# A change to a kernel

A Trainium2 kernel in raw Bass. Each change is traced through the code before it is run; then its result is given, and at the end why.

## The inputs

From the reference program:

~~~python
D_MODEL = 2048
BATCH = 1
SEQ = 256
DEPTH = 1
N_DN_HEADS = 8
DN_HEAD_DIM = 128
DN_WIDTH = N_DN_HEADS * DN_HEAD_DIM
N_FOURIER_GROUPS = 8
FOURIER_GROUP_DIM = 128
FOURIER_WIDTH = N_FOURIER_GROUPS * FOURIER_GROUP_DIM
CONV_WIDTH = 5
CHUNK = 64
D_FF = 4 * D_MODEL
N_BRANCHES = 2
EPS = 1e-6
SPLIT_SIZES = (DN_WIDTH, DN_WIDTH, DN_WIDTH, DN_WIDTH, FOURIER_WIDTH, 4 * N_DN_HEADS, N_BRANCHES * D_MODEL)
IN_WIDTH = int(sum(SPLIT_SIZES))
SPLIT_POINTS = tuple(int(s) for s in np.cumsum(SPLIT_SIZES)[:-1])
N_MEM = 256
BRANCH_W = 1024
N_BRANCH = 3
CHUNK_2 = 128
SG_GROUPS = 8
SG_GROUP_W = BRANCH_W // SG_GROUPS
SSM_GROUP_W = 16
SSM_GROUPS = BRANCH_W // SSM_GROUP_W
SSM_STATE = 64
XA_HEADS = 4
XA_HEAD_DIM = BRANCH_W // XA_HEADS
N_IN = 7 * BRANCH_W + N_BRANCH * D_MODEL
DT_MIN = 1e-3
DT_MAX = 1e-1
EIG_CLIP = 1e-4
_drawn_inputs = setup_inputs
def setup_inputs(seed=0):
    out = dict(first_inputs(seed))
    for name, value in second_inputs(seed + 1).items():
        if name != "x":
            out[name + "_2"] = value
    return out
def setup_inputs(seed=0):
    import zlib
    import numpy as np
    out = dict(_drawn_inputs(seed))
    spreads = {}
    factors = {'g_mix': 3.306,
     'g_dn_head': 6.559,
     'mem_norm_g_2': 8.0,
     'sg_ln_g_2': 30.955,
     'sg_ln_b_2': 200.0,
     'ssm_a_re_2': 64.0,
     'ssm_a_im_2': 24.024,
     'ssm_log_dt_2': 27.656,
     'ssm_b_re_2': 33.912,
     'ssm_b_im_2': 34.272,
     'ssm_c_re_2': 32.52,
     'ssm_c_im_2': 34.688,
     'glu_w_2': 25.193,
     'glu_b_2': 200.0,
     'g_mlp': 8.0,
     'sg_b_2': 5.139,
     'ssm_d_2': 3.3}
    for name, (base, spread) in spreads.items():
        noise = np.random.default_rng([zlib.crc32(name.encode()), seed]).standard_normal(out[name].shape)
        drawn = base * np.exp(spread * noise) if base else spread * noise
        out[name] = __import__('jax').numpy.asarray(drawn.astype(out[name].dtype))
    for name, factor in factors.items():
        out[name] = (out[name] * factor).astype(out[name].dtype)
    return out
~~~

## The kernel

This version passes the check below. Parts that the changes do not touch are left out, as marked.

~~~python
from contextlib import ExitStack
import numpy as np
import concourse.bass as bass
from concourse import mybir
F32 = mybir.dt.float32
F32R = mybir.dt.float32r
ALU = mybir.AluOpType
ACT = mybir.ActivationFunctionType
AX = mybir.AxisListType
P = 128
T = 256
NT = T // P
D = 2048
KD = D // P
W = 1024
KW = W // P
HD = 128
NW = 512
# ... lines 19 to 30 left out
    add = lambda name, n0, n1, units, by: c.extend((name, n, units, by) for n in range(n0, n1))
    add("w_f", 0, 2, 4, "act")
    for half in (0, 1):
# ... lines 34 to 87 left out
def mask_constants():
# ... lines 89 to 93 left out
    half = slice(0, 64)
# ... lines 95 to 103 left out
    cs = np.concatenate([np.cos(a), np.sin(a)], 1) / np.sqrt(T)
    d = np.arange(P)
    b = 2 * np.pi * np.outer(d, d) / P
    dft = np.concatenate([cs.reshape(NT, P, 2 * T)[0], cs.reshape(NT, P, 2 * T)[1],
                          np.cos(b) / np.sqrt(P), -np.sin(b) / np.sqrt(P)], 1)
    return out, dft.astype(np.float32)
def delta_steps(half):
    s = [("conv_in", half, 2, 0), ("conv_in", half, 2, 1), ("key_rows", half), ("pause",), ("conv_back", half, 2)]
    s += [("gram", half), ("decay", half), ("pause",), ("turn", half)]
# ... lines 113 to 119 stand in the diff
    s = {}
    put_at = lambda place, *step: s.setdefault(place, []).append(step)
    put = lambda slot, *step: put_at(2 * slot + 1, *step)
    f = end("w_f", 1)
    for part in range(4):
# ... lines 125 to 128 left out
    for half in (0, 1):
# ... lines 130 to 134 left out
        at = end("w_v", half)
# ... lines 136 to 143 left out
    at = 2 * end("w_gate_a", 3) - 1
    for part, place in enumerate((0, 2, 4, 6)):
# ... lines 146 to 179 left out
    for part in range(2, 11):
# ... lines 181 to 187 left out
        for part, place in enumerate((0, 2, 3, 5)):
# ... lines 189 to 191 left out
    for part in range(3):
# ... lines 193 to 224 left out
class Side:
    def __init__(self, key, eng, sems, old, new):
        self.key, self.eng, self.sems, self.old, self.new = key, eng, sems, old, new
        self.count, self.it, self.per = 0, None, None
    def done(self, *names):
        self.count += 1
        for n in names:
            self.new[n] = (self.key, self.count)
        return 1
    def _in_loop(self, key, value):
        return value if self.it is None else value + self.it * self.per[key]
    def engine_of(self, name):
        return self.old[name][0] if self.old else "act"
    def at(self, *names):
        marks = [self.old[n] if self.old else ("act", 1) for n in names]
        assert len({key for key, _ in marks}) == 1, names
        return self._in_loop(marks[0][0], max(value for _, value in marks))
    def here(self):
        assert self.count > 0
        return self._in_loop(self.key, self.count)
KB = 1024
def build(nc, t_in, out, old, new):
    with ExitStack() as ctx:
        sem = lambda n: ctx.enter_context(nc.semaphore(n))
# ... lines 249 to 251 left out
        def at(name, off, shape, dt=F32):
            return nc.alloc_sbuf_tensor_at(name, shape, dt, offset=base + off)
        def take(name, shape, dt=F32):
            n = int(np.prod(shape[1:])) * (2 if dt == mybir.dt.bfloat16 else 4)
            off = top[0]
            top[0] += -(-n // 64) * 64
            return at(name, off, shape, dt)
# ... lines 259 to 265 left out
        for i in range(2):
            b_hi.append(take(f"b{i}_hi", [P, KW, T], F32R))
            b_lo.append(take(f"b{i}_lo", [P, KW, T], F32R))
        small = take("small", [P, NSMALL - 896])
        levels = take("levels", [P, 896], mybir.dt.bfloat16)
# ... lines 271 to 276 stand in the diff
        for name, w in SMALL:
            if name == "level":
# ... lines 279 to 284 left out
        def region(name, kb, shape, dt=F32):
            assert dr + kb * KB + int(np.prod(shape[1:])) * 4 <= 52984 * 4, name
            return at(name, dr + kb * KB, shape, dt)
        qT = region("qT", 0, [P, 4, T])
        kT = region("kT", 4, [P, 4, T])
# ... lines 290 to 296 stand in the diff
        f_rows = region("f_rows", 48, [P, NT, W])
        work_c = region("work_c", 48, [P, 4, NW])
# ... lines 299 to 312 left out
        heads = region("heads", 24, [P, NT, 8, HD])
# ... lines 314 to 353 left out
        banks = ctx.enter_context(nc.psum_tensor("banks", [P, 4, NW], F32))
        spilled = nc.dram_tensor("spilled", [len(SPILLS), NT, P, NW], F32).ap()
        act_done, dve_done, pool_done, pe_done = (sem(f"{e}_done") for e in ("act", "dve", "pool", "pe"))
        done = {"act": act_done, "dve": dve_done, "pool": pool_done, "pe": pe_done}
# ... lines 358 to 369 left out
        e_gc = lambda t, d, half: slice(64 + t * 16 + d * 8 + 4 * half, 68 + t * 16 + d * 8 + 4 * half)
        e_kd = lambda t, d, half: slice(96 + t * 16 + d * 8 + 4 * half, 100 + t * 16 + d * 8 + 4 * half)
        e_gl = lambda c, d, half: slice(128 + c * 16 + d * 8 + 4 * half, 132 + c * 16 + d * 8 + 4 * half)
        bt = lambda t, d, half: slice(t * 16 + d * 8 + 4 * half, t * 16 + d * 8 + 4 * half + 4)
        def wide(ap, m):
            return ap.unsqueeze(2).broadcast_to([ap.shape[0], ap.shape[1], m])
        def many(ap, n):
            return ap.unsqueeze(1).broadcast_to([ap.shape[0], n, ap.shape[1]])
        def four(ap):
            return ap.rearrange("p (h c) -> p h c", h=4)
        def flat(ap):
            return ap.rearrange("p a b -> p (a b)")
        BANK_OF = old["bank"] if old else {}
        bank_of = lambda tag, j: banks[:, BANK_OF.get((tag, j), 0), :]
        prod_y = lambda ct: ts[:, ct % 2, 0:T]
# ... lines 385 to 393 stand in the diff
        by_head = lambda mask: mask.unsqueeze(2).broadcast_to([P, 2, 4, 64])
        bank = lambda i: banks[:, i, :]
# ... lines 396 to 399 left out
        def rows_src(rows, t, kt):
            return lambda q: rows[:, t, (kt + q) * P:(kt + q + 1) * P]
        def wide_jobs(rows, dst, mode, gains=None, ts_=range(NT), kts=KD):
# ... lines 403 to 643 left out
        def _(act):
# ... lines 645 to 682 left out
            def heads_in(j):
                act.wait_ge(pe_used, A_FREE["heads"])
                job("heads", j)
            def root(tag, c, n):
                act.wait_ge(dve_done, me.at(tag + ".inv"))
                act.activation(st_[:, c:c + n], st_[:, c:c + n], ACT.Sqrt)\
                    .then_inc(act_done, me.done(tag + ".rinv"))
# ... lines 690 to 779 left out
            def conv_norm(half, x):
                act.wait_ge(dve_done, me.at(f"conv{half}{x}.inv"))
                act.activation(flat(squares[:, :, :]), flat(squares[:, :, :]), ACT.Sqrt,
                    scale=1.0 / HD if x == 0 else 1.0)\
# ... lines 784 to 789 left out
            def decay(half):
                for t in range(NT):
                    act.wait_ge(pe_done, me.at(f"decay{half}{t}.D"))
                    if half:
                        act.wait_ge(pool_done, me.at(f"solT0{t}"))
                    act.activation(per_chunk(t)[EXP], bank_of(f"decay{half}{t}", 0), ACT.Exp)\
                        .then_inc(act_done, me.done(f"decay{half}{t}.E"))
            def turn(half):
                for t in range(NT):
                    act.wait_ge(pe_done, me.at(f"turn{half}{t}.M"))
                    act.activation(per_chunk(t)[MATT], bank_of(f"turnM{half}{t}", 0), ACT.Copy)\
                        .then_inc(act_done, me.done(f"turn{half}{t}.MT"))
                for t in range(NT):
                    act.wait_ge(pe_done, me.at(f"turn{half}{t}.Q"))
                    act.activation(flat(qkT[:, t]), bank_of(f"turnQ{half}{t}", 0), ACT.Copy)\
                        .then_inc(act_done, me.done(f"turn{half}{t}.QT"))
            def solve_y(half, n):
                for t in range(NT):
                    act.wait_ge(pe_done, me.at(f"solve{half}{t}{n}.Y"))
                    if n == 1:
# ... lines 810 to 821 stand in the diff
                    act.wait_ge(act_done, me.at("pre.hi"))
                    act.activation(T_(0), cols["log_dt"], ACT.Exp).then_inc(act_done, me.done("ssm.dt"))
                if part == 1:
                    act.wait_ge(dve_done, me.at("ssm.ab"))
                    act.activation(T_(4), T_(1), ACT.Exp).then_inc(act_done, me.done())
                    act.activation(T_(5), T_(1), ACT.Tanh, scale=0.5).then_inc(act_done, me.done())
                    act.activation(T_(6), T_(3), ACT.Sin).then_inc(act_done, me.done())
                    act.activation(T_(7), T_(3), ACT.Sin, scale=0.5).then_inc(act_done, me.done("ssm.sin"))
# ... lines 830 to 846 left out
            def turned(tag, dst, scale):
                for j in range(4):
                    t, q = j // 2, j % 2
                    act.wait_ge(pe_done, me.at(f"{tag}.{j}.T"))
                    act.activation(dst[:, 4 * q:4 * q + 4, t * P:(t + 1) * P], four(bank_of(tag, j)), ACT.Copy,
                        scale=scale)\
# ... lines 853 to 865 left out
            def xa_out(h):
                act.wait_ge(pe_done, me.at(f"xa{h}.O"))
                act.activation(flat(xqT[:, 2 * h:2 * h + 2, :]), bank_of("xo_", h), ACT.Copy)\
                    .then_inc(act_done, me.done(f"xa{h}.out"))
            def glu_rest():
                act.wait_ge(dve_emptied, emptied(INDEX[("glu_w", 1)], "dve"))
                act.activation(flat(glu[:, :, :]), flat(glu[:, :, :]), ACT.Sigmoid)\
# ... lines 873 to 879 stand in the diff
                     "merge_in": lambda n: rows_in("merge", n), "mem_in": lambda t, n: job(f"mem{t}", n),
                     "x_root": lambda: root("x", RMS["x"], NT), "mlp_root": lambda: root("mlp", RMS["mlp"], NT),
                     "mem_root": lambda t: root(f"mem{t}", RMS["mem"] + t, 1),
                     "final_root": lambda: root("final", RMS["final"], NT),
                     "pre_root": lambda: root("pre", RMS["pre"], NT),
# ... lines 885 to 904 left out
            root("out", RMS["out"], NT)
        @block.gpsimd
        def _(pool):
            me = Side("pool", pool, done, old, new)
            def pads(half):
                if half == 0:
                    pool.wait_ge(act_done, me.at("levels"))
# ... lines 912 to 918 stand in the diff
                pool.wait_ge(pe_done, me.at("fourier8.out"))
                pool.wait_ge(act_done, me.at("fourier7.P"))
                pool.memset(o_rows[:, :, 4 * half:4 * half + 4, :], 0.0).then_inc(pool_done, me.done(f"o_zero{half}"))
            def gram(half):
                pool.wait_ge(dve_done, me.at("decays.g", f"key{half}.1.0", f"conv{half}2.sum"))
                if half == 1:
                    pool.wait_ge(pe_done, me.at("scan0.3.out.PE"))
                    pool.wait_ge(dve_done, me.at("scan0.3.out.DVE"))
                for t in range(NT):
                    w = pairs(per_chunk(t)[SUM])
                    for d in range(2):
                        pool.tensor_tensor(w[:, d], many(upto[:, d], 4), wide(g_log[:, bt(t, d, half)], 64), ALU.mult)\
                            .then_inc(pool_done, me.done(f"gram{half}{t}.R"))
            def decay(half):
# ... lines 933 to 935 left out
                pool.tensor_tensor(pairs(e), pairs(e), by_head(upto[:, 1:3]), ALU.mult).then_inc(pool_done, me.done())
                pool.wait_ge(pool_done, me.here())
                for d in range(2):
                    pool.tensor_tensor(pairs(b)[:, d], pairs(e)[:, d], wide(beta[:, bt(t, d, half)], 64), ALU.mult)\
                        .then_inc(pool_done, me.done(f"decay{half}{t}.Eb"))
            def turn(half):
                for t in range(NT):
                    pool.wait_ge(act_done, me.at(f"turn{half}{t}.MT"))
                    pool.wait_ge(pe_done, me.at(f"decay{half}{t}.D"))
                    pool.tensor_tensor(pairs(per_chunk(t)[SUM]), pairs(per_chunk(t)[MATT]), by_head(level[:, 1]), ALU.mult)\
                        .then_inc(pool_done, me.done(f"solve{half}{t}1.Mt"))
            def solve_x(half, n):
                for t in range(NT):
                    if n < len(LEVELS) - 1:
                        pool.wait_ge(pe_done, me.at(f"solve{half}{t}{n}.Y"))
                        pool.tensor_tensor(pairs(per_chunk(t)[SUM]), pairs(per_chunk(t)[MATT]), by_head(level[:, n + 1]),
                                           ALU.mult).then_inc(pool_done, me.done(f"solve{half}{t}{n + 1}.Mt"))
                    else:
                        pool.wait_ge(dve_done, me.at(f"solve{half}{t}{n}.XT"))
                        for d in range(2):
# ... lines 956 to 961 stand in the diff
                    for d in range(2):
                        c, t, rs = chunk_of(st, d)
                        pool.tensor_tensor(state[:, d], state[:, d], wide(sc[:, e_gl(c, d, half)], HD), ALU.mult)\
                            .then_inc(pool_done, me.done(f"scan{half}.{st}.decayed{d}"))
            def ssm(i, part):
# ... lines 967 to 969 left out
                if i >= 2:
                    pool.wait_ge(dve_done, me.at(f"ssm{i - 2}.DVE"))
# ... lines 972 to 977 left out
                pool.wait_ge(pool_done, me.here())
# ... lines 979 to 1016 left out
        def _(dve):
# ... lines 1018 to 1048 left out
            def heads_in(j):
# ... lines 1050 to 1105 left out
            def pre_root():
# ... lines 1107 to 1109 left out
                dve.tensor_tensor(st_[:, c:c + NT], st_[:, c:c + NT], st_[:, f:f + NT], ALU.mult)\
                    .then_inc(dve_done, me.done("pre.scale"))
            def empty(i):
# ... lines 1113 to 1118 left out
                cs = slice(n * NW, (n + 1) * NW)
                for t in range(NT):
                    src = acc[:, i % 2, t, :]
                    if name in ("w_fourier", "w_dn_up"):
                        k = n + (4 if name == "w_dn_up" else 0)
                        if t == 0:
                            dve.wait_ge(loaded[f"gate{k % 2}"], 16 * (k // 2 + 1))
# ... lines 1126 to 1132 stand in the diff
                            dve.wait_ge(loaded["x2"], 16)
                        ins = dve.tensor_tensor(x_rows[:, t, cs], x_rows[:, t, cs], src, ALU.add)
                    elif name == "glu_w":
                        if n == 0 and t == 0:
                            dve.wait_ge(loaded["glu_b"], 16)
                        ins = dve.tensor_tensor(glu[:, t, cs], src, glu_b[:, cs], ALU.add)
# ... lines 1139 to 1168 left out
                        dve.scalar_tensor_tensor(xa[:, 16 * t:16 * t + 16], bank_of("sc", 0)[:, 32 * t + 16:32 * t + 32],
                                                 rms("x", t), cols["dt_bias"], ALU.mult, ALU.add)\
# ... lines 1171 to 1188 left out
            def conv_in(half, x, part):
# ... lines 1190 to 1197 left out
                for j in range(5):
                    for hd in (2 * part, 2 * part + 1):
# ... lines 1200 to 1202 left out
                        if j == 0:
                            dve.tensor_scalar(convT[:, hd, :], u, w, None, ALU.mult).then_inc(dve_done, me.done())
                        else:
                            dve.wait_ge(dve_done, me.count - 1)
                            dve.scalar_tensor_tensor(convT[:, hd, :], u, w, convT[:, hd, :], ALU.mult, ALU.add)\
                                .then_inc(dve_done, me.done(f"conv{half}{x}.sum"))
            def conv_norm(half, x):
                sq = flat(squares[:, :, :])
                for b in range(2):
                    dve.wait_ge(pe_done, me.at(f"norm{half}{x}.S{b}"))
# ... lines 1213 to 1217 left out
                if half == 1:
                    dve.wait_ge(pe_done, me.at("scan0.3.out.PE"))
                dst = qT if x == 0 else kT
                dve.tensor_tensor(flat(dst[:, :, :]), flat(convT[:, :, :]), sq, ALU.mult)\
# ... lines 1222 to 1227 stand in the diff
                        dve.tensor_tensor(k_dec[:, d, t], four(bank_of(f"key{half}", t)),
                            wide(sc[:, e_kd(t, d, half)], HD), ALU.mult)\
                            .then_inc(dve_done, me.done(f"key{half}.{t}.{d}"))
            def decay(half):
                t = 0
                e, b = per_chunk(t)[EXP], per_chunk(t)[INV]
                dve.wait_ge(act_done, me.at(f"decay{half}{t}.E"))
                dve.wait_ge(dve_done, me.here())
                dve.tensor_tensor(pairs(e), pairs(e), by_head(upto[:, 1:3]), ALU.mult).then_inc(dve_done, me.done())
# ... lines 1237 to 1241 left out
                for t in range(NT):
                    w = per_chunk(t)
                    dve.wait_ge(pe_done, me.at(f"gram{half}{t}"))
                    if t == 1:
                        dve.wait_ge(pool_done, me.at(f"decay{half}{t}.Eb"))
# ... lines 1247 to 1251 left out
            def turn(half):
                dve.wait_ge(dve_done, me.here())
                for t in range(NT):
# ... lines 1255 to 1257 left out
                    dve.wait_ge(act_done, me.at(f"turn{half}{t}.MT"))
# ... lines 1259 to 1261 left out
                for t in range(NT):
                    w = per_chunk(t)
                    dve.tensor_tensor(eight(w[INV]), many(cols["unit"], 8), eight(w[INV]), ALU.subtract)\
                        .then_inc(dve_done, me.done(f"turn{half}{t}.X"))
                    dve.tensor_tensor(eight(w[EXP]), many(cols["unit"], 8), eight(w[EXP]), ALU.subtract)\
                        .then_inc(dve_done, me.done(f"turn{half}{t}.XT"))
            def solve_x(half, n):
                dve.wait_ge(dve_done, me.here())
                for t in range(NT):
                    w = per_chunk(t)
                    dve.wait_ge(pe_done, me.at(f"solve{half}{t}{n}.Z"))
                    dve.tensor_tensor(w[EXP], w[EXP], bank_of(f"solveT{half}{t}{n}", 0), ALU.subtract)\
                        .then_inc(dve_done, me.done(f"solve{half}{t}{n}.XT"))
# ... lines 1275 to 1318 stand in the diff
                if part == 0:
                    dve.wait_ge(pe_done, me.at("scan1.3.out.PE"))
                    dve.tensor_tensor(rows(heads), rows(o_rows), rows(o_rows), ALU.mult).then_inc(dve_done, me.done())
                if part == 1:
                    dve.tensor_reduce(st_[:, 64:80], rows(heads), AX.X, ALU.add).then_inc(dve_done, me.done())
                    dve.wait_ge(dve_done, me.here())
                    dve.tensor_scalar(st_[:, 64:80], st_[:, 64:80], 1.0 / HD, EPS, ALU.mult, ALU.add)\
                        .then_inc(dve_done, me.done())
                    dve.wait_ge(dve_done, me.here())
                    dve.reciprocal(st_[:, 64:80], st_[:, 64:80]).then_inc(dve_done, me.done("heads.inv"))
                if part == 2:
                    dve.wait_ge(act_done, me.at("heads.rinv"))
# ... lines 1331 to 1336 left out
            def ssm_small(part):
# ... lines 1338 to 1418 left out
                if part == 2:
# ... lines 1420 to 1434 left out
                    for u in range(2):
                        rs, cs = slice(64 * u, 64 * u + 64), slice(16 * u, 16 * u + 16)
# ... lines 1437 to 1528 left out
            def sg_norm(part):
                rows = [av[:, t, :] for t in range(NT)]
# ... lines 1531 to 1594 left out
            def glu_rest():
                dve.wait_ge(act_done, me.at("glu.sig"))
                for j in range(4):
# ... lines 1598 to 1600 left out
                    dve.tensor_tensor(o, o, bank_of("gr", j), ALU.mult).then_inc(dve_done, me.done())
            def glu_gate():
                dve.wait_ge(dve_done, me.here())
                dve.wait_ge(loaded["bg"], 32)
                dve.tensor_tensor(flat(glu[:, :, :]), flat(glu[:, :, :]), flat(bg_rows[:, :, :]), ALU.mult)\
                    .then_inc(dve_done, me.done("glu.rows"))
            def tables():
                dve.wait_ge(loaded["rest"], 16)
                dve.tensor_tensor(pre_gain, cols["g_final"], cols["pre_g"], ALU.mult).then_inc(dve_done, me.done())
                dve.wait_ge(act_done, me.at("w_sc.hi"))
                dve.tensor_tensor(flat(w_sc_lo[:, :, :]), w_sc[:, :], flat(w_sc_hi[:, :, :]).bitcast(F32), ALU.subtract)\
# ... lines 1612 to 1618 stand in the diff
                     "x_root": lambda: inverse("x", NT, 4, RMS["x"]),
                     "mlp_root": lambda: inverse("mlp", NT, 4, RMS["mlp"]),
# ... lines 1621 to 1650 left out
        def _(pe):
            me = Side("pe", pe, done, old, new)
            last_use = [None] * 4
            turn_of_banks = [0]
            def take_bank(tag, j, reader):
                turn_of_banks[0] += 1
# ... lines 1657 to 1664 stand in the diff
                tag = {"w_f": "x", "w_o": "y", "w_mlp_up": "mlp", "w2_bx": "pre", "w_out": "merge"}.get(name)
                if tag and me.it is None:
# ... lines 1667 to 1670 left out
                tag = {"w_fourier": "fourier8", "w_dn_up": "heads", "xa_wv": "mem1", "glu_w": "gelu",
# ... lines 1672 to 1677 left out
            def unit(n, part):
# ... lines 1679 to 1694 left out
                for k in range(part * KU // 2, (part + 1) * KU // 2):
# ... lines 1696 to 1698 left out
                    for t in range(NT):
                        tk = slice(t * P, (t + 1) * P)
# ... lines 1701 to 1739 left out
            def heads_in(j):
# ... lines 1741 to 1798 left out
            def conv_in(half, x, part):
# ... lines 1800 to 1802 left out
                for b_ in range(2):
                    b = take_bank(f"conv{half}{x}", b_, f"conv{half}{x}.pad{b_}")
                    for h in range(2):
                        for t in range(NT):
                            hd = 2 * b_ + h
                            ins = pe.transpose(b[:, h * T + t * P:h * T + (t + 1) * P], qkv[:, x, t, hd * P:(hd + 1) * P], ident)
                    ins.then_inc(pe_done, me.done(f"conv{half}{x}.T{b_}"))
            def conv_norm(half, x):
                pe.wait_ge(act_done, me.at(f"conv{half}{x}.sq"))
                for b_ in range(2):
                    b = take_bank(f"norm{half}{x}", b_, f"conv{half}{x}.inv")
                    pe.matmul(b, ones, flat(squares[:, 2 * b_:2 * b_ + 2, :]), start=True, stop=True)\
                        .then_inc(pe_done, me.done(f"norm{half}{x}.S{b_}"))
            def conv_back(half, x):
                pe.wait_ge(act_done, me.at(f"conv{half}{x}.silu"))
                for t in range(NT):
                    b = take_bank(f"v{half}", t, f"v{half}.rows{t}")
                    for hd in range(4):
                        ins = pe.transpose(b[:, hd * P:(hd + 1) * P], convT[:, hd, t * P:(t + 1) * P], ident)
                    ins.then_inc(pe_done, me.done(f"v{half}.T{t}"))
# ... lines 1823 to 1829 stand in the diff
            def by_chunk(b, lhs, rhs, name):
                for k in range(8):
                    cs = slice(64 * k, 64 * k + 64)
                    for c in range(2):
                        rs = slice(64 * c, 64 * c + 64)
                        ins = pe.matmul(b[rs, cs], lhs[rs, cs], rhs(k, rs), start=True, stop=True)
                ins.then_inc(pe_done, me.done(name))
            def gram(half):
                pe.wait_ge(dve_done, me.at(f"qT{half}", f"kT{half}"))
                for t in range(NT):
                    b = take_bank(f"gram{half}{t}", 0, f"decay{half}{t}.Q")
                    for z, x in enumerate((kT, qT)):
                        for hd in range(4):
                            cs = slice(64 * (4 * z + hd), 64 * (4 * z + hd) + 64)
                            for c in range(2):
                                tk = slice(t * P + 64 * c, t * P + 64 * c + 64)
# ... lines 1846 to 1853 left out
            def turn(half):
# ... lines 1855 to 1859 left out
            def solve_y(half, n):
                for t in range(NT):
# ... lines 1862 to 1864 left out
                    pe.wait_ge(pool_done, me.at(f"solve{half}{t}{n}.Mt"))
                    b = take_bank(f"solveY{half}{t}{n}", 0, f"solve{half}{t}{n}.Yc")
                    by_chunk(b, w[SUM], lambda k, rs: w[INV][rs, 64 * k:64 * k + 64], f"solve{half}{t}{n}.Y")
            def solve_x(half, n):
                for t in range(NT):
                    w = per_chunk(t)
                    pe.wait_ge(act_done, me.at(f"solve{half}{t}{n}.Yc"))
                    pe.wait_ge(dve_done, me.at(f"turn{half}{t}.XT" if n == 1 else f"solve{half}{t}{n - 1}.XT"))
                    b = take_bank(f"solveT{half}{t}{n}", 0, f"solve{half}{t}{n}.XT")
                    last = n == len(LEVELS) - 1
                    by_chunk(b, w[MAT], lambda k, rs: w[EXP][rs, 64 * k:64 * k + 64],
                             f"solve{half}{t}{n}.Z" if last else f"solve{half}{t}{n}.ZT")
# ... lines 1877 to 1939 stand in the diff
                    b = take_bank(tag, j, f"{tag}.{j}.{readers}")
# ... lines 1941 to 2006 left out
            def xa_out(h):
# ... lines 2008 to 2014 left out
                ins.then_inc(pe_done, me.done(f"xa{h}.O"))
# ... lines 2016 to 2028 left out
            def hidden_jobs(p, j):
                pe.wait_ge(act_emptied, value(me, emptied(INDEX[("w_mlp_up", 2 * p + j)], "act"), 4 * NT))
# ... lines 2031 to 2037 stand in the diff
                     "sg_in": sg_in, "xa_k": xa_k, "xa_q": xa_q, "xa_score": xa_score, "xa_prob": xa_prob,
# ... lines 2039 to 2050 left out
def chunk_of(st, d):
    c = st if d == 0 else 3 - st
    return c, c // 2, slice(64 * (c % 2), 64 * (c % 2) + 64)
# ... lines 2054 to 2056 left out
def laid_out(i):
# ... lines 2058 to 2078 left out
    state = lambda a: a[0].reshape(32, P).T
# ... lines 2080 to 2107 left out
def program(nc, shapes, marks):
    t_in = {k: nc.dram_tensor(f"in_{k}", shape, F32, kind="ExternalInput").ap() for k, shape in shapes.items()}
    out = nc.dram_tensor("out_0", (1, T, D), F32, kind="ExternalOutput").ap()
    new = {"bank": {}}
# ... lines 2112 to 2123 left out
~~~

## The check

Each version is built for the chip and then run in the instruction-level simulator with its race detector on. The run must end, and the outputs must be finite and agree with the reference within bounds. A version can fail by a data race, a semaphore race, a deadlock, NaN or inf, wrong values, a read of memory that it has not written, or a refusal by the build. The simulator fills memory that was never written with NaN and refuses most reads of bytes that still belong to an earlier tile.

## Change 1, to the kernel above

~~~diff
--- before.py
+++ after.py
@@ -113,7 +113,7 @@
     for n in range(1, len(LEVELS)):
         s += [("solve_y", half, n), ("solve_x", half, n)]
     for st in range(4):
-        s += [("scan_in", half, st), ("scan_new", half, st), ("scan_out", half, st)]
+        s += [("scan_w", half, st)] * (st > 0) + [("scan_new", half, st), ("scan_out", half, st)]
     return s
 SSM_PLACES = 7
 def schedule():
@@ -271,6 +271,7 @@
         ts = take("ts", [P, 2, NW])
         sc = take("sc", [P, 320])
         st_ = take("stats", [P, 144])
+        e_both = take("e_both", [P, 32])
         dr = top[0]
         cols = {}
         off = 0
@@ -290,7 +291,9 @@
         v_rows = region("v_rows", 8, [P, NT, 4, HD])
         k_dec = region("k_dec", 12, [P, 2, NT, 4, HD])
         solT = region("solT", 20, [P, NT, 8, 64])
-        qkT = region("qkT", 28, [P, NT, 8, 64])
+        qkT = region("qkT", 24, [P, NT, 8, 64])
+        wT = region("wT", 28, [P, 2, 8, 64])
+        k_neg = region("k_neg", 32, [P, NT, 4, HD])
         qkv = region("qkv", 20, [P, 3, NT, NW])
         state = region("state", 36, [P, 2, 4, HD])
         o_rows = region("o_rows", 40, [P, NT, 8, HD])
@@ -385,9 +388,10 @@
         ptmp = region("ptmp", 45, [P, 2 * T])
         scr = region("scr", 47, [P, 256])
         wb = [work_b[:, i, :] for i in range(8)] + [work_c[:, i, :] for i in range(4)]
-        RG, EM, EB = (lambda d: wb[d]), (lambda d: wb[2 + d]), (lambda d: wb[4 + d])
+        o_scaled, v_new = wb[2], wb[4]
         per_chunk = lambda t: [wb[6 * t + i] for i in range(6)]
         SUM, EXP, INV, MAT, ATT, MATT = range(6)
+        solE = lambda t: per_chunk(t)[SUM]
         eight = lambda ap: ap.rearrange("p (k c) -> p k c", k=8)
         both = lambda ap: ap.rearrange("p (d k) -> p d k", d=2)
         pairs = lambda ap: ap.rearrange("p (d h c) -> p d h c", d=2, h=4)
@@ -810,12 +814,20 @@
                         act.wait_ge(dve_done, me.at(f"turn{half}{t}.X"))
                     act.activation(per_chunk(t)[MAT], bank_of(f"solveY{half}{t}{n}", 0), ACT.Copy)\
                         .then_inc(act_done, me.done(f"solve{half}{t}{n}.Yc"))
+            def key_rows(half):
+                for t in range(NT):
+                    act.wait_ge(pe_done, me.at(f"key{half}.T{t}"))
+                    act.activation(k_neg[:, t], four(bank_of(f"key{half}", t)), ACT.Copy, scale=-1.0)\
+                        .then_inc(act_done, me.done(f"kneg{half}.{t}"))
+            def scan_w(half, st):
+                for d in range(2):
+                    act.wait_ge(pe_done, me.at(f"scan{half}.{st}.W{d}"))
+                    act.activation(flat(wT[:, st % 2, 4 * d:4 * d + 4]), bank_of(f"scanW{half}{st}", d)[:, 0:256], ACT.Copy)\
+                        .then_inc(act_done, me.done(f"scan{half}.{st}.w{d}"))
             def scan_new(half, st):
-                for d in range(2):
-                    c, t, rs = chunk_of(st, d)
-                    act.wait_ge(pe_done, me.at(f"scan{half}.{st}.new{d}"))
-                    act.activation(EB(d)[rs, :], bank_of(f"scanN{half}{st}", d)[rs, :], ACT.Copy)\
-                        .then_inc(act_done, me.done(f"scan{half}.{st}.vnew{d}"))
+                act.wait_ge(pe_done, me.at(f"scan{half}.{st}.new"))
+                act.activation(v_new, bank_of(f"scanN{half}{st}", 0), ACT.Copy)\
+                    .then_inc(act_done, me.done(f"scan{half}.{st}.vnew"))
             def ssm_small(part):
                 T_ = lambda i: ssm_t[:, i, :]
                 if part == 0:
@@ -873,7 +885,7 @@
                     .then_inc(act_done, me.done("glu.sig"))
             steps = {"tables": tables, "scalars": scalars, "decays": decays, "fourier": fourier, "conv_in": conv_in, "conv_norm": conv_norm,
                      "conv_back": conv_back, "decay": decay, "turn": turn, "solve_y": solve_y,
-                     "scan_new": scan_new, "heads_norm": lambda part: root("heads", 64, 16) if part == 1 else None,
+                     "scan_new": scan_new, "scan_w": scan_w, "key_rows": key_rows, "heads_norm": lambda part: root("heads", 64, 16) if part == 1 else None,
                      "heads_in": heads_in,
                      "x_in": lambda n: rows_in("x", n), "y_in": lambda n: rows_in("y", n),
                      "mlp_in": lambda n: rows_in("mlp", n), "pre_in": lambda n: rows_in("pre", n),
@@ -912,7 +924,7 @@
                 else:
                     pool.wait_ge(pe_done, me.at("scan0.3.out.PE"))
                     pool.wait_ge(dve_done, me.at("scan0.3.out.DVE"))
-                    pool.wait_ge(act_done, me.at("scan0.3.vnew1"))
+                    pool.wait_ge(act_done, me.at("scan0.3.vnew"))
                 pool.memset(padT[:, :, 0:2], 0.0).then_inc(pool_done, me.done())
                 pool.memset(padT[:, :, 258:260], 0.0).then_inc(pool_done, me.done("pad0" if half == 0 else "pad1"))
             def key_rows(half):
@@ -956,6 +968,11 @@
                             pool.tensor_tensor(solT[:, t, 4 * d:4 * d + 4], pairs(per_chunk(t)[EXP])[:, d],
                                                wide(beta[:, bt(t, d, half)], 64), ALU.mult)\
                                 .then_inc(pool_done, me.done(f"solT{half}{t}"))
+                        pool.wait_ge(pool_done, me.here())
+                        for d in range(2):
+                            pool.tensor_tensor(pairs(solE(t))[:, d], solT[:, t, 4 * d:4 * d + 4],
+                                               wide(sc[:, e_gc(t, d, half)], 64), ALU.mult)\
+                                .then_inc(pool_done, me.done(f"solE{half}{t}"))
             def scan_new(half, st):
                 if st in (1, 2):
                     pool.wait_ge(pe_done, me.at(f"scan{half}.{st}.in.PE"))
@@ -1126,7 +1143,7 @@
                         dst = y_rows[:, t, cs] if k < 4 else gate_in[:, k % 2, t, :]
                         if k == 0 and t == 0:
                             dve.wait_ge(pe_done, me.at("scan1.3.out.PE"))
-                            dve.wait_ge(act_done, me.at("scan1.3.vnew0", "scan1.3.vnew1"))
+                            dve.wait_ge(act_done, me.at("scan1.3.vnew"))
                         ins = dve.tensor_tensor(dst, src, gate_in[:, k % 2, t, :], ALU.mult)
                     elif name in ("w_o",) or name.startswith("w_mlp_down"):
                         if name == "w_o" and n == 0 and t == 0:
@@ -1222,6 +1239,12 @@
                     .then_inc(dve_done, me.done(f"{'qk'[x]}T{half}"))
             def key_rows(half):
                 dve.wait_ge(act_done, me.at("e_sc"))
+                for st in range(1, 4 if half == 0 else 1):
+                    for d in range(2):
+                        c, t, rs = chunk_of(st, d)
+                        o = 64 + 16 * t + 8 * d
+                        dve.tensor_copy(e_both[rs, 8 * st:8 * st + 8], sc[rs, o:o + 8])\
+                            .then_inc(dve_done, me.done("e_both"))
                 for t in range(NT):
                     dve.wait_ge(pe_done, me.at(f"key{half}.T{t}"))
                     for d in range(2):
@@ -1275,44 +1298,39 @@
                     if n < len(LEVELS) - 1:
                         dve.tensor_tensor(w[INV], w[INV], bank_of(f"solveZ{half}{t}{n}", 0), ALU.subtract)\
                             .then_inc(dve_done, me.done(f"solve{half}{t}{n}.X"))
-            def scan_in(half, st):
+            def scan_new(half, st):
                 if st == 0:
                     return
+                dve.wait_ge(pe_done, me.at(f"scan{half}.{st}.in.PE"))
+                dve.wait_ge(dve_done, me.here())
+                dve.tensor_tensor(four(o_scaled), four(bank_of(f"scanO{half}{st}", 0)),
+                                  wide(e_both[:, 8 * st + 4 * half:8 * st + 4 * half + 4], HD), ALU.mult)\
+                    .then_inc(dve_done, me.done(f"scan{half}.{st}.Oe"))
+            def scan_out(half, st):
+                for d in range(2 if st < 3 else 0):
+                    dve.wait_ge(pe_done, me.at(f"scan{half}.{st}.dS{d}"))
+                    b = four(bank_of(f"scanS{half}{st}", d))
+                    if st == 0:
+                        if half:
+                            dve.wait_ge(pe_done, me.at("scan0.3.out.PE"))
+                        dve.tensor_copy(state[:, d], b).then_inc(dve_done, me.done(f"scan{half}.{st}.S{d}"))
+                    else:
+                        dve.wait_ge(pool_done, me.at(f"scan{half}.{st}.decayed{d}"))
+                        dve.tensor_tensor(state[:, d], state[:, d], b, ALU.add)\
+                            .then_inc(dve_done, me.done(f"scan{half}.{st}.S{d}"))
+                dve.wait_ge(pe_done, me.at(f"scan{half}.{st}.o2"))
+                dve.wait_ge(dve_done, me.here())
+                o = bank_of(f"scanQ{half}{st}", 0)
+                if st:
+                    dve.tensor_tensor(o_scaled, o_scaled, o, ALU.add).then_inc(dve_done, me.done())
+                    dve.wait_ge(dve_done, me.here())
+                    o = o_scaled
+                dve.wait_ge(pool_done, me.at(f"o_zero{half}"))
                 for d in range(2):
                     c, t, rs = chunk_of(st, d)
-                    e = wide(sc[rs, e_gc(t, d, half)], HD)
-                    dve.wait_ge(pe_done, me.at(f"scan{half}.{st}.P{d}"))
-                    dve.wait_ge(act_done, me.at(f"v{half}.rows{t}"))
-                    dve.tensor_tensor(four(RG(d)[rs, :]), four(bank_of(f"scanP{half}{st}", d)[rs, :]), e, ALU.mult)\
-                        .then_inc(dve_done, me.done())
-                    dve.wait_ge(pe_done, me.at(f"scan{half}.{st}.O{d}"))
-                    dve.tensor_tensor(four(EM(d)[rs, :]), four(bank_of(f"scanO{half}{st}", d)[rs, :]), e, ALU.mult)\
-                        .then_inc(dve_done, me.done())
-                    dve.wait_ge(dve_done, me.here())
-                    dve.tensor_tensor(four(RG(d)[rs, :]), v_rows[rs, t], four(RG(d)[rs, :]), ALU.subtract)\
-                        .then_inc(dve_done, me.done(f"scan{half}.{st}.r{d}"))
                     o_ = o_rows[rs, t, 4 * half:4 * half + 4, :]
-                    dve.tensor_tensor(o_, o_, four(EM(d)[rs, :]), ALU.add).then_inc(dve_done, me.done())
-            def scan_out(half, st):
-                for d in range(2):
-                    c, t, rs = chunk_of(st, d)
-                    dve.wait_ge(pe_done, me.at(f"scan{half}.{st}.o2{d}"))
-                    dve.wait_ge(pool_done, me.at(f"o_zero{half}"))
-                    dve.wait_ge(dve_done, me.here())
-                    o_ = o_rows[rs, t, 4 * half:4 * half + 4, :]
-                    dve.tensor_tensor(o_, o_, four(bank_of(f"scanQ{half}{st}", d)[rs, :]), ALU.add)\
+                    dve.tensor_tensor(o_, o_, four(o[rs, :]), ALU.add)\
                         .then_inc(dve_done, me.done(f"scan{half}.{st}.out.DVE"))
-                    if st < 3:
-                        dve.wait_ge(pe_done, me.at(f"scan{half}.{st}.dS{d}"))
-                        b = four(bank_of(f"scanS{half}{st}", d))
-                        if st == 0:
-                            if half:
-                                dve.wait_ge(pe_done, me.at("scan0.3.out.PE"))
-                            dve.tensor_copy(state[:, d], b).then_inc(dve_done, me.done(f"scan{half}.{st}.S{d}"))
-                        else:
-                            dve.wait_ge(pool_done, me.at(f"scan{half}.{st}.decayed{d}"))
-                            dve.tensor_tensor(state[:, d], state[:, d], b, ALU.add)\
-                                .then_inc(dve_done, me.done(f"scan{half}.{st}.S{d}"))
             def heads_norm(part):
                 rows = lambda x: x[:, :, :, :].rearrange("p t h c -> p (t h) c")
                 dve.wait_ge(dve_done, me.here())
@@ -1612,7 +1630,7 @@
                     .then_inc(dve_done, me.done("w_sc.lo"))
             steps = {"tables": tables, "scalars": scalars, "fourier": fourier, "conv_in": conv_in,
                      "conv_norm": conv_norm, "key_rows": key_rows, "decay": decay, "turn": turn, "solve_x": solve_x,
-                     "scan_in": scan_in, "scan_out": scan_out, "heads_norm": heads_norm, "heads_in": heads_in,
+                     "scan_new": scan_new, "scan_out": scan_out, "heads_norm": heads_norm, "heads_in": heads_in,
                      "x_in": lambda n: rows_in("x", n), "y_in": lambda n: rows_in("y", n),
                      "mlp_in": lambda n: rows_in("mlp", n), "pre_in": lambda n: rows_in("pre", n),
                      "merge_in": lambda n: rows_in("merge", n), "mem_in": mem_in,
@@ -1657,8 +1675,10 @@
                 return this_bank((turn_of_banks[0] - 1) % 4, tag, j, reader)
             def this_bank(i, tag, j, reader):
                 new["bank"][(tag, j)] = i
-                if last_use[i] and me.it is None:
-                    pe.wait_ge(done[me.engine_of(last_use[i])], me.at(last_use[i]))
+                readers = last_use[i] if isinstance(last_use[i], tuple) else (last_use[i],)
+                for r in readers:
+                    if r and me.it is None:
+                        pe.wait_ge(done[me.engine_of(r)], me.at(r))
                 last_use[i] = reader
                 return bank(i)
             def operand_ready(name, u):
@@ -1823,7 +1843,7 @@
             def key_rows(half):
                 pe.wait_ge(dve_done, me.at(f"kT{half}"))
                 for t in range(NT):
-                    b = take_bank(f"key{half}", t, f"key{half}.{t}.1")
+                    b = take_bank(f"key{half}", t, (f"key{half}.{t}.1", f"kneg{half}.{t}"))
                     for hd in range(4):
                         ins = pe.transpose(b[:, hd * P:(hd + 1) * P], kT[:, hd, t * P:(t + 1) * P], ident)
                     ins.then_inc(pe_done, me.done(f"key{half}.T{t}"))
@@ -1877,63 +1897,63 @@
                     if not last:
                         b = take_bank(f"solveZ{half}{t}{n}", 0, f"solve{half}{t}{n}.X")
                         by_chunk(b, w[EXP], lambda k, rs: w[MAT][rs, 64 * k:64 * k + 64], f"solve{half}{t}{n}.Z")
-            def both_directions(pairs):
+            def both_directions(st, b, lhs, rhs, start=True, stop=True):
                 for hd in range(4):
-                    for b, rs, lhs, rhs, names in pairs:
-                        ins = pe.matmul(b[rs, hd * P:(hd + 1) * P], lhs(hd), rhs(hd), start=True, stop=True)
-                        if hd == 3:
-                            ins.then_inc(pe_done, me.done(*names))
-            def scan_in(half, st):
-                if st == 0:
-                    return
-                pe.wait_ge(dve_done, me.at(f"scan{half}.{st - 1}.S0", f"scan{half}.{st - 1}.S1"))
-                for tag, x, z in (("scanP", kT, "P"), ("scanO", qT, "O")):
-                    pairs = []
                     for d in range(2):
                         c, t, rs = chunk_of(st, d)
-                        b = take_bank(f"{tag}{half}{st}", d, f"scan{half}.{st}.r{d}")
-                        lhs = lambda hd, x=x, tk=slice(64 * c, 64 * c + 64): x[:, hd, tk]
-                        rhs = lambda hd, d=d: state[:, d, hd, :]
-                        names = [f"scan{half}.{st}.{z}{d}"] + ([f"scan{half}.{st}.in.PE"] if z == "O" and d else [])
-                        pairs.append((b, rs, lhs, rhs, names))
-                    both_directions(pairs)
+                        ins = pe.matmul(b(d, rs)[:, hd * P:(hd + 1) * P], lhs(d, t, rs, hd), rhs(d, t, rs, hd),
+                                        start=start, stop=stop)
+                return ins
+            def scan_w(half, st):
+                ts_ = [chunk_of(st, d)[1] for d in range(2)]
+                for t in ts_:
+                    pe.wait_ge(pool_done, me.at(f"solE{half}{t}"))
+                    pe.wait_ge(act_done, me.at(f"kneg{half}.{t}"))
+                b = [take_bank(f"scanW{half}{st}", d, f"scan{half}.{st}.w{d}") for d in range(2)]
+                for hd in range(4):
+                    for d in range(2):
+                        c, t, rs = chunk_of(st, d)
+                        cs = slice(64 * (4 * d + hd), 64 * (4 * d + hd) + 64)
+                        ins = pe.matmul(b[d][:, 64 * hd:64 * hd + 64], k_neg[rs, t, hd, :], solE(t)[rs, cs], start=True, stop=True)
+                        if hd == 3:
+                            ins.then_inc(pe_done, me.done(f"scan{half}.{st}.W{d}"))
             def scan_new(half, st):
-                pairs = []
                 for d in range(2):
-                    c, t, rs = chunk_of(st, d)
+                    t = chunk_of(st, d)[1]
                     pe.wait_ge(pool_done, me.at(f"solT{half}{t}"))
                     pe.wait_ge(act_done, me.at(f"v{half}.rows{t}"))
-                    if st:
-                        pe.wait_ge(dve_done, me.at(f"scan{half}.{st}.r{d}"))
-                    b = take_bank(f"scanN{half}{st}", d, f"scan{half}.{st}.vnew{d}")
-                    lhs = lambda hd, d=d, t=t, rs=rs: solT[rs, t, 4 * d + hd, :]
-                    if st:
-                        rhs = lambda hd, d=d, rs=rs: RG(d)[rs, hd * P:(hd + 1) * P]
-                    else:
-                        rhs = lambda hd, t=t, rs=rs: v_rows[rs, t, hd, :]
-                    pairs.append((b, rs, lhs, rhs, [f"scan{half}.{st}.new{d}"]))
-                both_directions(pairs)
+                b = take_bank(f"scanN{half}{st}", 0, f"scan{half}.{st}.vnew")
+                ins = both_directions(st, lambda d, rs: b[rs, :], lambda d, t, rs, hd: solT[rs, t, 4 * d + hd, :],
+                                      lambda d, t, rs, hd: v_rows[rs, t, hd, :], stop=st == 0)
+                if st:
+                    pe.wait_ge(dve_done, me.at(f"scan{half}.{st - 1}.S0", f"scan{half}.{st - 1}.S1"))
+                    pe.wait_ge(act_done, me.at(f"scan{half}.{st}.w0", f"scan{half}.{st}.w1"))
+                    ins = both_directions(st, lambda d, rs: b[rs, :], lambda d, t, rs, hd: wT[:, st % 2, 4 * d + hd, :],
+                                          lambda d, t, rs, hd: state[:, d, hd, :], start=False)
+                ins.then_inc(pe_done, me.done(f"scan{half}.{st}.new"))
+                if st:
+                    o = take_bank(f"scanO{half}{st}", 0, f"scan{half}.{st}.Oe")
+                    at_ = lambda d: slice(64 * chunk_of(st, d)[0], 64 * chunk_of(st, d)[0] + 64)
+                    both_directions(st, lambda d, rs: o[rs, :], lambda d, t, rs, hd: qT[:, hd, at_(d)],
+                                    lambda d, t, rs, hd: state[:, d, hd, :])\
+                        .then_inc(pe_done, me.done(f"scan{half}.{st}.in.PE"))
             def scan_out(half, st):
-                decayed, within = [], []
-                for d in range(2):
-                    c, t, rs = chunk_of(st, d)
-                    pe.wait_ge(act_done, me.at(f"scan{half}.{st}.vnew{d}", f"turn{half}{t}.QT"))
-                    pe.wait_ge(dve_done, me.at(f"key{half}.{t}.{d}"))
-                    v = lambda hd, d=d, rs=rs: EB(d)[rs, hd * P:(hd + 1) * P]
-                    if st < 3:
-                        b = take_bank(f"scanS{half}{st}", d, f"scan{half}.{st}.S{d}")
-                        lhs = lambda hd, d=d, t=t, rs=rs: k_dec[rs, d, t, hd, :]
-                        decayed.append((b, slice(0, P), lhs, v, [f"scan{half}.{st}.dS{d}"]))
-                both_directions(decayed)
-                for d in range(2):
-                    c, t, rs = chunk_of(st, d)
-                    v = lambda hd, d=d, rs=rs: EB(d)[rs, hd * P:(hd + 1) * P]
-                    b = take_bank(f"scanQ{half}{st}", d, f"scan{half}.{st}.out.DVE")
-                    lhs = lambda hd, d=d, t=t, rs=rs: qkT[rs, t, 4 * d + hd, :]
-                    within.append((b, rs, lhs, v, [f"scan{half}.{st}.o2{d}"]))
-                both_directions(within)
+                pe.wait_ge(act_done, me.at(f"scan{half}.{st}.vnew", f"turn{half}0.QT", f"turn{half}1.QT"))
+                pe.wait_ge(dve_done, me.at(f"key{half}.1.1"))
+                v = lambda d, t, rs, hd: v_new[rs, hd * P:(hd + 1) * P]
+                if st < 3:
+                    b = [take_bank(f"scanS{half}{st}", d, f"scan{half}.{st}.S{d}") for d in range(2)]
+                    for hd in range(4):
+                        for d in range(2):
+                            c, t, rs = chunk_of(st, d)
+                            ins = pe.matmul(b[d][:, hd * P:(hd + 1) * P], k_dec[rs, d, t, hd, :], v(d, t, rs, hd),
+                                            start=True, stop=True)
+                            if hd == 3:
+                                ins.then_inc(pe_done, me.done(f"scan{half}.{st}.dS{d}"))
+                b = take_bank(f"scanQ{half}{st}", 0, f"scan{half}.{st}.out.DVE")
+                both_directions(st, lambda d, rs: b[rs, :], lambda d, t, rs, hd: qkT[rs, t, 4 * d + hd, :], v)\
+                    .then_inc(pe_done, me.done(f"scan{half}.{st}.o2"))
                 new[f"scan{half}.{st}.out.PE"] = ("pe", me.count)
-                new[f"scan{half}.{st}.new.PE"] = ("pe", me.count)
             def turned(tag, src, readers="t"):
                 for j in range(4):
                     t, q = j // 2, j % 2
@@ -2031,7 +2051,7 @@
                 jobs(f"hidden{p}.{j}")
             steps = {"scalars": scalars, "decays": decays, "fourier": fourier, "conv_in": conv_in, "conv_norm": conv_norm,
                      "conv_back": conv_back, "key_rows": key_rows, "gram": gram, "decay": decay, "turn": turn,
-                     "solve_y": solve_y, "solve_x": solve_x, "scan_in": scan_in, "scan_new": scan_new,
+                     "solve_y": solve_y, "solve_x": solve_x, "scan_w": scan_w, "scan_new": scan_new,
                      "scan_out": scan_out,
                      "heads_in": heads_in, "x_in": x_in, "y_in": y_in, "mlp_in": mlp_in, "pre_in": pre_in,
                      "mem_in": mem_in, "hidden": hidden_jobs, "ssm_u": ssm_u, "ssm": ssm, "sg_mix": sg_mix,
~~~

### Trace

1. Hunks in order.
- Schedule: `scan_in` goes; `scan_w` runs for st 1 to 3.
- `e_both` [P,32] is taken before `dr`.
- `qkT` moves to 24 KB; new `wT` (28 KB) and `k_neg` (32 KB).
- `RG/EM/EB` become `o_scaled = wb[2]`, `v_new = wb[4]`; `solE(t)` is `per_chunk(t)[SUM]`.
- ACT: new `key_rows` (bank `key` to `k_neg`), new `scan_w`, `scan_new` copies one whole bank; steps table.
- POOL `pads`, DVE `empty`: waits renamed to `vnew`.
- POOL `solve_x`: writes `solE`.
- DVE: `key_rows` fills `e_both`; `scan_new` and `scan_out` rewritten; steps table.
- PE: `this_bank` accepts several readers; `key` bank gets two; `scan_w`, `scan_new`, `scan_out` rewritten, with `scanN`, `scanO`, `scanQ` one bank for both directions; steps table.

2. Space. `e_both` is 32×4 = 128 B, so `dr` rises by 128. The assert in `region` needs `dr` and the largest region, which are left out. `solT` is 2×8×64×4 = 4 KB (20–24), `qkT` 24–28, `wT` 28–32, `k_neg` 32–36, `state` starts at 36. These five do not overlap one another.

3. `k_neg` against `qkv`. `qkv` is 3×2×512×4 = 12 KB at 20–32, so `k_neg` lies just above it. `qkT` and `wT` alias `qkv`. Their writers follow PE steps (`turn.Q`, `scan.W`) that PE issues after the transposes of `conv_in`, each with its increment on the instruction. Other regions over 32–36 KB are in lines left out.

4. Two readers of the `key` bank. PE writes it and signals `key{half}.T{t}`.
- ACT: `act.wait_ge(pe_done, me.at(f"key{half}.T{t}"))`, then a Copy from `four(bank_of(f"key{half}", t))`.
- DVE: `dve.wait_ge(pe_done, me.at(f"key{half}.T{t}"))`, then two `tensor_tensor` reading the same bank, for d = 0 and 1.

Half 0, t = 0: both engines are released by the same count and both read all 128 partitions and 512 columns. Does anything order them? DVE's only ACT wait here is `e_sc`, before the loop. ACT's function has no `dve_done` wait. The tuple in `take_bank` only holds back the next PE writer. The Trainium skill, "PSUM — Partial Sum Buffer", says two different engines on one bank and quadrant at once collide, a ScalarE read with a VectorE read included, and that colliding reads return wrong data. Nothing printed separates the two, for either t or half. This is a PSUM bank conflict.

5. `e_both`. Half 0: st = 1, d = 0 gives c = 1, t = 0, rows 64:128, `o` = 64. For d = 1, c = 2, t = 1, rows 0:64, `o` = 88. At st = 3: d = 0 gives rows 64:128, d = 1 rows 0:64. Columns 8:32 are fully written, for both halves of the heads. `range(1, 1)` skips half 1. Reads are at `8*st + 4*half`, from 8 to 32, behind `dve.wait_ge(dve_done, me.here())`. Columns 0:8 are never read.

6. `solE`. It is written to `wb[0]` and `wb[6]` after `me.here()`, which covers the `solT` writes. PE's last read of `SUM` is `solve.Y` at the last n. `solve.XT` follows `Z`, which follows `Yc`, which follows `Y`, so the overwrite is ordered. `o_scaled` and `v_new` are slots 2 and 4, apart from slots 0 and 6. PE waits on `solE{half}{t}` and `kneg{half}.{t}` before reading.

7. `scan_w`. The matmul takes `k_neg[rs, t, hd, :]` [64,128] and `solE[rs, cs]` [64,64], giving [128,64]. The two directions use different banks. Four heads fill columns 0:256, which is the range ACT copies. Each matmul is start and stop, so nothing accumulates. `wT[:, 1]` is rewritten at st = 3 after `W`, which PE completes after `scan_new(1)` read it.

8. `scanN`, first pass. `both_directions` loops hd outside and d inside, with `start=True`. At st = 1, d = 1 writes partitions 0:64 (quadrants 0 and 1) at columns 0:128, 128:256, 256:384 and 384:512. The same PSUM page states that a first-flagged matmul clears the written-bits of the whole 2 KiB bank on the quadrants it writes, leaving the data.
- hd 0 clears the bank and sets 0:128.
- hd 1 clears again and sets 128:256; hd 2 does likewise.
- hd 3 leaves only 384:512 set.

The same holds for d = 0 on partitions 64:128.

9. `scanN`, second pass, `start=False`. For hd 0 to 2 the bits are clear, so `wT·state` overwrites `solT·v` instead of adding to it. Only hd 3 accumulates. For st = 1, 2, 3, `v_new` lacks its value term in three of four heads, in both halves. At st = 0 there is no second pass and the result is right. The damage feeds `state` and `o_rows`. It is finite and happens on every schedule, unless the builder refuses four groups left open with `stop=False`; the Trainium skill does not say whether it does.

10. Row tiles sharing a bank. In `scanN` pass one and in `scanQ`, d = 0 uses operand rows and output partitions `rs`, and d = 1 uses the opposite half at every st (0:64 against 64:128 at st = 0). The outputs fall in different quadrants of the bank, while the measured collision between row tiles concerns one bank and quadrant. Pass two and `scanO` contract over 128 rows and are column tiles. No conflict follows from these lines.

11. Scan waits.
- `scanO` reads `state` after the `S0/S1` wait. POOL scales `state` only after `in.PE`, which is on the last `scanO` matmul and so also follows pass two.
- The ACT write of `v_new` at st+1 follows `new`, which completes after the `scanQ` matmuls of st, since matmuls finish in program order.
- `o_scaled` is rewritten behind `me.here()`.
- DVE's dropped wait on `v{half}.rows{t}` went with its read of `v_rows`.
- `key{half}.1.1` is the highest key count and covers all four `k_dec` blocks.
- The final add takes `o_` and `o[rs, :]` from the same start partition.

12. Cycles. Banks rotate by four: W0, W1, N, O, S0, S1, Q. Each `take_bank` waits on a reader of an earlier PE result. `S0` reuses W0's bank (reader `w0`, done) and `Q` reuses N's (reader `vnew`, already waited on). No wait points forward. `new.PE` is dropped; no printed line uses it.

13. Weighing. Two faults stand. The overwrite of step 9, if nothing refuses the open groups, shows only when outputs are compared at the end. The unordered ACT and DVE reads of step 4 come earlier, at `key_rows(0)`, and lack any ordering edge whatever the timing, so a detector that works by ordering stops there. If the conflict is reported only on real overlap, or read against read passes unreported, wrong values follow. The forecast is a PSUM bank conflict first, with wrong values behind it.

Verdict before the run: it fails with a data race (chance of passing: 3 in 100).

### Result

The version failed with a data race.

~~~text
PsumBankConflict: PSUM bank conflict (core 0): DVE READ(banks) and the earlier Activation READ(banks) both use PSUM bank 5, partitions 0-31, and nothing orders them: the earlier instruction is Activation instruction #83 and engine DVE is only synchronized with Activation instructions through #82.
Prior Instruction I-1559 : ACT Activation wait:S[pe_done]>=38 out=[dt.float32@k_neg_71_set:[[1024, 128], [1, 512]]] in=[dt.float32@banks_set+512:[[2048, 128], [1, 512]], 0, -1, 0] func=ActivationFunctionType.Copy  update:S[act_done]++1
Current Instruction I-3976 : DVE TensorTensor wait:S[pe_done]>=38 out=[dt.float32@k_dec_67_set:[[2048, 128], [1, 512]]] in=[dt.float32@banks_set+512:[[2048, 128], [1, 512]], dt.float32@sc_61_set+96:[[320, 128], [1, 4], [0, 128]]] op=AluOpType.mult  update:S[dve_done]++1
~~~

## Trying a fix

Step 4 found it: I-1559 fills k_neg and I-3976 fills k_dec from physical bank 5 (banks_set+512), both behind pe_done>=38. DVE knows Activation through #82, not reader #83. DVE must wait on kneg{half}.{t}. Step 9's written-bits loss in scanN is mended too.

~~~diff
--- before.py
+++ after.py
@@ -1248,4 +1248,5 @@
                 for t in range(NT):
                     dve.wait_ge(pe_done, me.at(f"key{half}.T{t}"))
+                    dve.wait_ge(act_done, me.at(f"kneg{half}.{t}"))
                     for d in range(2):
                         dve.tensor_tensor(k_dec[:, d, t], four(bank_of(f"key{half}", t)),
@@ -1903,5 +1904,5 @@
                         c, t, rs = chunk_of(st, d)
                         ins = pe.matmul(b(d, rs)[:, hd * P:(hd + 1) * P], lhs(d, t, rs, hd), rhs(d, t, rs, hd),
-                                        start=start, stop=stop)
+                                        start=start and (stop or hd == 0), stop=stop)
                 return ins
             def scan_w(half, st):
~~~

The new wait puts each DVE read of the key bank after ACT's; ACT's key_rows waits only on PE, so no cycle shows. In scanN only hd 0 of each direction clears the bits; hd 1 to 3 then overwrite, and pass two adds in all four heads. Left-out users of 32 to 36 KB and of the written area of qkv, and the handling of groups opened without a start flag, remain the risks. Chance of passing: 77 in 100.

The patched version stopped with an error in the simulator.

~~~text
RuntimeError: I-8360: start=False matmul into banks outside an open accumulation group in that PSUM bank (none started, already stopped, or the data belongs to another group): missing start=True?
~~~

### A second try, on top of the first

The first fault is gone: the PSUM conflict over the key bank no longer shows, and a fault that it hid does. The patch for the second fault fell short. The message refuses I-8360, a start=False matmul outside an open group. It names no step. Likely it is in scanN, where the first try opened hd 1 to 3 with start=False, and where pass two begins only after all four heads of pass one. Restoring start=True alone would bring back step 9: each start clears the written-bits of the bank on the quadrants that it writes, so hd 0 to 2 would lose the solT product. A repair must finish each head and direction before the next one starts. The waits for state and wT move ahead, and each start=True matmul of solT is followed at once by its start=False matmul of wT.

~~~diff
--- before.py
+++ after.py
@@ -1904,5 +1904,5 @@
                         c, t, rs = chunk_of(st, d)
                         ins = pe.matmul(b(d, rs)[:, hd * P:(hd + 1) * P], lhs(d, t, rs, hd), rhs(d, t, rs, hd),
-                                        start=start and (stop or hd == 0), stop=stop)
+                                        start=start, stop=stop)
                 return ins
             def scan_w(half, st):
@@ -1925,11 +1925,14 @@
                     pe.wait_ge(act_done, me.at(f"v{half}.rows{t}"))
                 b = take_bank(f"scanN{half}{st}", 0, f"scan{half}.{st}.vnew")
-                ins = both_directions(st, lambda d, rs: b[rs, :], lambda d, t, rs, hd: solT[rs, t, 4 * d + hd, :],
-                                      lambda d, t, rs, hd: v_rows[rs, t, hd, :], stop=st == 0)
                 if st:
                     pe.wait_ge(dve_done, me.at(f"scan{half}.{st - 1}.S0", f"scan{half}.{st - 1}.S1"))
                     pe.wait_ge(act_done, me.at(f"scan{half}.{st}.w0", f"scan{half}.{st}.w1"))
-                    ins = both_directions(st, lambda d, rs: b[rs, :], lambda d, t, rs, hd: wT[:, st % 2, 4 * d + hd, :],
-                                          lambda d, t, rs, hd: state[:, d, hd, :], start=False)
+                for hd in range(4):
+                    for d in range(2):
+                        c, t, rs = chunk_of(st, d)
+                        dst = b[rs, hd * P:(hd + 1) * P]
+                        ins = pe.matmul(dst, solT[rs, t, 4 * d + hd, :], v_rows[rs, t, hd, :], start=True, stop=st == 0)
+                        if st:
+                            ins = pe.matmul(dst, wT[:, st % 2, 4 * d + hd, :], state[:, d, hd, :], start=False, stop=True)
                 ins.then_inc(pe_done, me.done(f"scan{half}.{st}.new"))
                 if st:
~~~

Each scanN group now opens, accumulates and closes before another start clears its bits, so neither the refusal nor the overwrite should remain. The moved waits name results that PE has already fed, S0 and S1 of the step before and w0 and w1 of this one, so no cycle follows. The increment still sits on the last matmul. Aliases of k_neg, qkT and wT in left-out lines are the main risk. Chance of passing: 80 in 100.

The patched version passed the check.

The run confirms the patched version in the simulator; it was not run on a chip. Both faults are cured, but the moved waits order more than needed: `solT`·`v_rows` no longer overlaps the wait for `state` and `wT`. No run parted those waits from the interleaving. "A repair must finish each head" is too strong: one group per direction, opened at hd 0 and closed at hd 3 of pass two, fits the page's rule. The first try closed it at hd 0, with `stop=True`, before hd 1; that likely explains "already stopped".

## Why change 1 failed

The rule, two engines on one bank and quadrant need an order even when both read, stands in the Trainium skill, "PSUM — Partial Sum Buffer". Before the change DVE was the bank's named sole reader, `key{half}.{t}.1`. By that page a chip is harmed when the reads overlap: an error status and wrong data read (not run).

The second rule: where a `start=False` matmul issued as here, with no flags but `start` and `stop`, is meant to add, it needs its own group still open in the simulator, as the message puts it, and by the same page its written-bits still set on a chip. Before the change each `scanN` product was one matmul with `start=True, stop=True`, so no later clearing could matter.

The trace in hindsight. Step 4 decided the first result: it set the two waits on `key{half}.T{t}` side by side and applied the read-against-read rule. Steps 8 and 9 bore on the second fault.

The first result settles step 13's doubt: the checker reports unordered reads of one bank by two engines. It also shows that the build accepts the four groups left open with `stop=False` (step 9) and that the `region` assert holds (step 2). Steps 2, 3 and 12 rested partly on left-out lines: `dr`, other regions over 32–36 KB, users of `new.PE`; the pass of the patched version bears them out.

The overwrite itself was never seen in a run. The first try changed its flags and met the simulator's rule on open groups, which the trace had not weighed, so whether wrong values or a refusal would have followed in the failing version stays open. The patched version closes each sum before the next start.

To carry over. When a change gives a PSUM bank a second reading engine, check that, where the two read the same quadrant, one read is ordered after the other, directly or through other waits, not only that both wait on TensorE and that the next writer waits on both. When several sums share one bank and quadrant and a later pass adds to them, check that no `start` falls between a sum's first and last matmul, and that no `stop` closes a group that a later `start=False` matmul still needs.
